# A change to a kernel

A Trainium2 kernel in Tile for eight cores. Each change is traced through the code before it is run; then its result is given, and at the end why.

## The inputs

From the reference program:

~~~python
D_MODEL = 1024
BATCH = 1
SEQ = 256
DEPTH = 2
GRID_W = 64
CTX_LEN = 256
HEAD_DIM = 64
ROPE_THETA = 10000.0
EPS = 1e-6
N_SUB = 3
N_MOD = 3 * N_SUB
D_FF = 2816
S5_WIDTH = D_MODEL // 2
S5_GROUP = 16
S5_GROUPS = S5_WIDTH // S5_GROUP
S5_STATE = 64
S5_MIN_STEP = 1e-3
S5_MAX_STEP = 1e-1
GA_HEADS = (D_MODEL // 2) // HEAD_DIM
GA_KV = GA_HEADS // 4
AB_IN = S5_WIDTH + (GA_HEADS + 2 * GA_KV) * HEAD_DIM
Q_BLOCK = 128
WIN_HEADS = D_MODEL // HEAD_DIM
WIN_KV = WIN_HEADS // 4
WINDOW = 128
WIN_BLOCK = 128
WIN_IN = (WIN_HEADS + 2 * WIN_KV) * HEAD_DIM
N_EVEN = (DEPTH + 1) // 2
N_ODD = DEPTH // 2
kernel_name = 'hybrid_s5_gqa_swa_macaron_dit'
_drawn_inputs = setup_float32
def setup_float32(seed: int = 0) -> dict:
    key = jax.random.key(0)
    ks = iter(jax.random.split(key, 32))
    f32 = jnp.float32
    def nrm(shape, scale):
        return scale * jax.random.normal(next(ks), shape, f32)
    d = D_MODEL
    g, p, hh = S5_GROUPS, S5_STATE, S5_GROUP
    return {
        'x': nrm((BATCH, SEQ, d), 1.0),
        'c': nrm((BATCH, d), 1.0),
        'ctx': nrm((BATCH, CTX_LEN, d), 1.0),
        'c_ctx': nrm((d,), 1.0),
        'mod_w': nrm((DEPTH, d, N_MOD * d), 0.5 * d ** -0.5),
        'mod_b': nrm((DEPTH, N_MOD * d), 0.01),
        'norm_g': 1.0 + nrm((DEPTH, N_SUB, d), 0.02),
        'ffn_wg': nrm((DEPTH, 2, d, D_FF), d ** -0.5),
        'ffn_wu': nrm((DEPTH, 2, d, D_FF), d ** -0.5),
        'ffn_wd': nrm((DEPTH, 2, D_FF, d), D_FF ** -0.5),
        'w_out': nrm((DEPTH, d, d), d ** -0.5),
        'qk_norm': 1.0 + nrm((DEPTH, 2, HEAD_DIM), 0.02),
        'ab_w_in': nrm((N_EVEN, d, AB_IN), d ** -0.5),
        's5_lam_re': -0.5 + nrm((N_EVEN, 2, g, p), 0.01),
        's5_lam_im': jnp.pi * jnp.arange(p, dtype=f32) + nrm((N_EVEN, 2, g, p), 0.01),
        's5_b_re': nrm((N_EVEN, 2, g, p, hh), (2 * hh) ** -0.5),
        's5_b_im': nrm((N_EVEN, 2, g, p, hh), (2 * hh) ** -0.5),
        's5_c_re': nrm((N_EVEN, 2, g, hh, p), p ** -0.5),
        's5_c_im': nrm((N_EVEN, 2, g, hh, p), p ** -0.5),
        's5_log_step': jax.random.uniform(next(ks), (N_EVEN, 2, g), f32,
                                          math.log(S5_MIN_STEP), math.log(S5_MAX_STEP)),
        's5_d': nrm((N_EVEN, S5_WIDTH), 1.0),
        's5_glu_w': nrm((N_EVEN, 2, S5_WIDTH, S5_WIDTH), S5_WIDTH ** -0.5),
        'win_w_in': nrm((N_ODD, d, WIN_IN), d ** -0.5),
        'win_sink': nrm((N_ODD, WIN_HEADS), 0.5),
    }
def setup_float32(seed=0):
    import zlib
    import numpy as np
    out = dict(_drawn_inputs(seed))
    spreads = {}
    factors = {'mod_b': 5.682,
     'norm_g': 8.0,
     'qk_norm': 8.0,
     's5_lam_re': 64.0,
     's5_lam_im': 37.736,
     's5_b_re': 51.808,
     's5_b_im': 53.976,
     's5_c_re': 53.112,
     's5_c_im': 55.536,
     's5_log_step': 42.336,
     'win_sink': 8.0}
    for name, (base, spread) in spreads.items():
        noise = np.random.default_rng([zlib.crc32(name.encode()), seed]).standard_normal(out[name].shape)
        drawn = base * np.exp(spread * noise) if base else spread * noise
        out[name] = jnp.asarray(drawn.astype(out[name].dtype))
    for name, factor in factors.items():
        out[name] = (out[name] * factor).astype(out[name].dtype)
    return out
def setup_inputs():
    return {k: jnp.asarray(v).astype(jnp.bfloat16) for k, v in setup_float32(0).items()}
~~~

## The kernel

This version passes the check below. Parts that the changes do not touch are left out, as marked.

~~~python
import math
import numpy as np
import ml_dtypes
from concourse import mybir
import concourse.bass as bass
AF = mybir.ActivationFunctionType
ALU = mybir.AluOpType
AX = mybir.AxisListType
BF = mybir.dt.bfloat16
F16 = mybir.dt.float16
F32 = mybir.dt.float32
I32 = mybir.dt.int32
PSUM = bass.MemoryType.PSUM
CORES = ("core_a", "core_b", "hbm")
GROUP = [list(range(8))]
EPS = 1e-6
CH = ((0, 128), (128, 128), (256, 96))
def input_shard_spec():
    return {
        "x": (None, CORES, None),
        "ctx": (None, CORES, None),
        "c": (None, CORES),
# ... lines 23 to 37 left out
def rope_tables():
    inv = 10000.0 ** (-np.arange(16, dtype=np.float32) / 16)
    n = np.arange(256)
    r, col = (n // 64).astype(np.float32), (n % 64).astype(np.float32)
    ang = np.concatenate([r[:, None] * inv, col[:, None] * inv], -1)
    cos, sin = np.cos(ang), np.sin(ang)
    c2 = np.concatenate([cos, cos], -1).reshape(2, 128, 64).transpose(1, 0, 2)
    s2 = np.concatenate([-sin, sin], -1).reshape(2, 128, 64).transpose(1, 0, 2)
    return np.ascontiguousarray(np.concatenate([c2, s2], 1).astype(np.float32))
class K:
    def __init__(self, tc, ins, outs):
        self.tc, self.nc, self.ins, self.out = tc, tc.nc, ins, outs[0]
        self.n = 0
    def nm(self, p):
        self.n += 1
        return f"{p}_{self.n}"
    def t(self, pool, shape, dtype, tag):
        return pool.tile(shape, dtype, tag=tag, name=self.nm(tag))
    def constants(self):
        nc, P = self.nc, self.cst
        kk = np.arange(128)
        m0 = np.where(kk[None, :] <= kk[:, None], 0.0, -1e30)
# ... lines 60 to 62 left out
        self.cb = P.tile([128, 384], BF, name="cb")
        self.idb = self.cb[:, 0:128]
        self.mask = self.cb[:, 128:384].rearrange("p (i k) -> p i k", i=2)
        self.id16 = P.tile([128, 128], F16, name="id16")
        self.ones = P.tile([128, 128], BF, name="ones")
        self.warm = P.tile([128, 1], F32, name="warm")
# ... lines 69 to 77 left out
        self.cf = P.tile([128, 320], F32, name="cf")
# ... lines 79 to 88 left out
        self.ch = P.tile([128, 1856], F16, name="ch")
        self.selI = self.ch[0:64, 0:960].rearrange("p (g c) -> p g c", g=4)
        self.selO = self.ch[:, 960:1856].rearrange("p (t c) -> p t c", t=8)
    def load_first(self):
        nc, P, ins = self.nc, self.cst, self.ins
        self.xin = self.t(self.hTp, [64, 1024], BF, "hk")
        self.cin = P.tile([128, 2], BF, name="cin")
        self.mbn = P.tile([72, 2, 128], BF, name="mbn")
        self.ngn = P.tile([48, 128], BF, name="ngn")
# ... lines 98 to 105 left out
    def load_small(self):
        nc, P, ins = self.nc, self.cst, self.ins
        self.lamn = P.tile([8, 2, 64], BF, name="lamn")
        self.lsn = P.tile([4, 2], BF, name="lsn")
        self.bn = P.tile([128, 2, 4, 16], BF, name="bn")
        self.cn = P.tile([64, 2, 2, 64], BF, name="cn")
        self.dB = P.tile([128, 64], BF, name="dB")
        self.qkb = P.tile([128, 2, 128], BF, name="qkb")
        self.sinkb = P.tile([128, 2], BF, name="sinkb")
        yield self.lsn[:], ins["s5_log_step"][0].rearrange("d g -> g d")
        yield self.lamn[0:4], ins["s5_lam_re"][0].rearrange("d g p -> g d p")
        yield self.lamn[4:8], ins["s5_lam_im"][0].rearrange("d g p -> g d p")
        yield self.cf[:], self.cf_d[:, :]
        for r, n in enumerate(("s5_c_re", "s5_c_im")):
            yield self.cn[:, r], ins[n][0].rearrange("d g h p -> (g h) d p")
        for r, n in enumerate(("s5_b_re", "s5_b_im")):
            for d in range(2):
                yield self.bn[d * 64:d * 64 + 64, r], ins[n][0, d].rearrange("g p h -> p g h")
        yield self.dB[:], ins["s5_d"].rearrange("o p -> (o p)").partition_broadcast(128)
        yield self.qkb[:].rearrange("p a b -> p (a b)"), ins["qk_norm"].rearrange("l a b -> (l a b)").partition_broadcast(128)
        yield self.sinkb[:], ins["win_sink"].rearrange("o h -> (o h)").partition_broadcast(128)
        yield self.ch[:], self.ch_d[:, :]
    def load_mod(self, l, j0, j1, step=12):
        for j in range(j0, j1, step):
            c = slice(j * 128, (j + step) * 128)
            yield self.modw[l][:, c], self.ins["mod_w"][l][:, c]
    def load_ffn(self, l, i):
        ins = self.ins
        wg = self.t(self.wff, [128, 8, 352], BF, "wg")
        wu = self.t(self.wff, [128, 8, 352], BF, "wu")
        wd = self.t(self.wff, [128, 3, 1024], BF, "wd")
        self.ff[l, i] = (wg, wu, wd)
        for w, n in ((wg, "ffn_wg"), (wu, "ffn_wu")):
            for k in (0, 4):
                yield w[:, k:k + 4], ins[n][l, i].rearrange("(k p) f -> p k f", p=128)[:, k:k + 4]
        for c, (o, n) in enumerate(CH):
            yield wd[0:n, c, :], ins["ffn_wd"][l, i][o:o + n]
    def load_mix(self, l):
        ins, pid = self.ins, self.pid
        w = self.t(self.wmx, [128, 8, 256], BF, "win")
        self.win[l] = w
        src = (ins["ab_w_in"] if l == 0 else ins["win_w_in"])[0]
        if l == 0:
            cols = ((0, 64, pid * 64), (64, 64, pid * 64 + 512), (128, 64, (pid // 4) * 64 + 1024), (192, 64, (pid // 4) * 64 + 1152))
        else:
            cols = ((0, 128, pid * 128), (128, 64, (pid // 2) * 64 + 1024), (192, 64, (pid // 2) * 64 + 1280))
        for o, m, st in cols:
            yield w[:, :, o:o + m], src[:, bass.ds(st, m)].rearrange("(k p) n -> p k n", p=128)
    def perm(self, src, c):
        return src.rearrange("(R c l) n -> c R l n", R=8, c=4)[c]
    def load_wout(self, l):
        w = self.t(self.wmx, [128, 8, 1024], BF, "wout")
        src = self.ins["w_out"][l]
        self.wout[l] = w
        n = 8 if l == 1 else 4
        for c in range(0, 8 - n):
            yield w[:, 4 + c, :], self.perm(src[512:1024], c)
        for k in range(0, n, 2):
            yield w[:, k:k + 2, :], src.rearrange("(k p) n -> p k n", p=128)[:, k:k + 2]
    def load_glu(self):
        w = self.wmx.tile([128, 2, 4, 512], BF, name="wglu")
        self.glu = w
        for z in range(2):
            for c in range(4):
                yield w[:, z, c, :], self.perm(self.ins["s5_glu_w"][0, z], c)
    def silu_c(self):
        nc, P = self.nc, self.cst
        t = P.tile([128, 2], F32, name="ct")
        a = P.tile([128, 2], F32, name="ca")
        self.cs = P.tile([128, 2], F16, name="cs")
        nc.scalar.activation(t[:], self.cin[:], AF.Tanh, scale=0.5)
        nc.vector.tensor_scalar(out=a[:], in0=t[:], scalar1=0.5, scalar2=0.5, op0=ALU.mult, op1=ALU.add)
        nc.vector.tensor_tensor(out=self.cs[:], in0=a[:], in1=self.cin[:], op=ALU.mult)
    def params(self):
        nc, P = self.nc, self.cst
        self.mbT = P.tile([128, 2, 72], F32, name="mbT")
        self.ngT = P.tile([128, 48], F32, name="ngT")
        ps = self.t(self.ps_mx, [128, 1024], BF, "mx")
        for l in range(2):
            nc.tensor.transpose(ps[:, l * 72:l * 72 + 72], self.mbn[:, l, :], self.idb[0:72, 0:72])
        nc.tensor.transpose(ps[:, 144:192], self.ngn[:], self.idb[0:48, 0:48])
        nc.vector.tensor_copy(self.mbT[:].rearrange("p l j -> p (l j)"), ps[:, 0:144])
        nc.vector.tensor_copy(self.ngT[:], ps[:, 144:192])
    def rope_params(self):
        nc, P = self.nc, self.cst
        V = nc.vector
        self.rA = P.tile([128, 2, 2, 2, 64], F32, name="rA")
        self.rB = P.tile([128, 2, 2, 2, 64], F32, name="rB")
        self.qkg = P.tile([128, 2, 2, 64], F32, name="qkg")
        self.sinkf = P.tile([128, 2], F32, name="sinkf")
        self.nsink = P.tile([128, 2], F32, name="nsink")
        V.tensor_copy(self.sinkf[:], self.sinkb[:])
        V.tensor_scalar(out=self.nsink[:], in0=self.sinkb[:], scalar1=-1.0, scalar2=None, op0=ALU.mult)
        q = self.qkb[:].rearrange("p l (a d) -> p l a d", a=2)
        V.tensor_scalar(out=self.qkg[:, :, 0], in0=q[:, :, 0], scalar1=0.125, scalar2=None, op0=ALU.mult)
        V.tensor_copy(self.qkg[:, :, 1], q[:, :, 1])
        yield 0, 0.1, 0, 9
        for l in range(2):
            for a in range(2):
                g = self.qkg[:, l, a]
                gs = g.rearrange("p (h j) -> p h j", h=2)
                nc.gpsimd.tensor_tensor(out=self.rA[:, l, a], in0=self.rope[:, 0:2, :],
                                in1=g.unsqueeze(1).to_broadcast([128, 2, 64]), op=ALU.mult)
                for h in range(2):
                    nc.gpsimd.tensor_tensor(out=self.rB[:, l, a, :, h * 32:h * 32 + 32],
                                    in0=self.rope[:, 2:4, h * 32:h * 32 + 32],
                                    in1=gs[:, 1 - h:2 - h, :].to_broadcast([128, 2, 32]), op=ALU.mult)
                yield 0, 0.1, 0, 9
    def mods(self, l, j0, j1):
        nc, tc = self.nc, self.tc
        nj = j1 - j0
        part = self.cst.tile([128, nj * 2], F32, name=self.nm("mpart"))
        for jb in range(j0, j1, 24):
# ... lines 219 to 222 left out
            if jb + 24 < j1:
                yield 0.9, 0, 0.3
        allp = self.t(self.tmp, [128, 1152], F32, "mall")[:, 0:nj * 16].rearrange("p (r j) -> p r j", r=8)
        with tc.collective(replica_groups=GROUP, shared_outs=[allp], sems=1, stream="mod") as cc:
            inc = cc.remote_dma_broadcast_einops(allp, part[:], remote_sem=cc.sems[0], repeat="R p k -> S p R k")
# ... lines 228 to 232 left out
        for i in range(3):
# ... lines 234 to 236 left out
            for s in (1, 0):
                G = self.cst.tile([128, 8], F32, name=f"G{l}{i}{s}")
                nc.vector.scalar_tensor_tensor(out=G[:], in0=m[:, b + 8:b + 16, s], scalar=1.0,
                                               in1=self.ngT[:, (l * 3 + i) * 8:(l * 3 + i) * 8 + 8], op0=ALU.add, op1=ALU.mult)
                gt = self.cst.tile([128, 8], F32, name=f"gt{l}{i}{s}")
                nc.vector.tensor_scalar(out=gt[:], in0=m[:, b + 16:b + 24, s], scalar1=16.0 if i != 1 else 1.0, scalar2=None, op0=ALU.mult)
                self.G[l, i, s], self.gt[l, i, s] = G, gt
        yield 0, 1.0, 0
    def init_x(self):
        nc = self.nc
        ps = self.t(self.ps_mx, [128, 1024], BF, "mx")
        for k in range(8):
            nc.tensor.transpose(ps[:, k * 64:k * 64 + 64], self.xin[:, k * 128:(k + 1) * 128], self.idb[0:64, 0:64])
        v = ps[:, 0:512].rearrange("p (k s t) -> p s k t", k=8, s=2)
        for s in (1, 0):
            nc.vector.tensor_copy(self.X[s][:], v[:, s])
    def newton(self, y, w, shape):
        nc = self.nc
        t = self.t(self.tmp, shape, F32, "nw_t%d" % shape[1])
        nc.vector.tensor_scalar(out=y[:].bitcast(I32), in0=w[:].bitcast(I32), scalar1=-0.5, scalar2=519526879.0, op0=ALU.mult, op1=ALU.add)
        for _ in range(2):
            nc.vector.tensor_tensor(out=t[:], in0=y[:], in1=y[:], op=ALU.mult)
            nc.vector.tensor_tensor(out=t[:], in0=t[:], in1=w[:], op=ALU.mult)
            nc.vector.scalar_tensor_tensor(out=y[:], in0=t[:], scalar=1.5, in1=y[:], op0=ALU.add, op1=ALU.mult)
    def norm_stat(self, s):
        nc = self.nc
        X = self.X[s]
        sq = self.t(self.tmp, [128, 8, 32], BF, f"sq{s}")
        nc.scalar.activation(sq[:], X[:], AF.Square)
        return sq
    def norm_rs(self, s, sq):
        nc = self.nc
        ps = self.t(self.ps_sm, [128, 512], F32, "sm")
        for k in range(8):
            nc.tensor.matmul(ps[:, 0:32], lhsT=self.ones[:], rhs=sq[:, k, :], start=(k == 0), stop=(k == 7))
        w = self.t(self.tmp, [128, 32], F32, f"nw_w{s}")
        y = self.t(self.tmp, [128, 32], F32, f"nw_y{s}")
        nc.vector.tensor_scalar(out=w[:], in0=ps[:, 0:32], scalar1=-0.5, scalar2=-0.5 * EPS, op0=ALU.mult, op1=ALU.add)
        self.newton(y, w, [128, 32])
        return y
    def times(self, out, x, y, axis):
        self.nc.vector.tensor_tensor(out=out, in0=x, in1=y.unsqueeze(axis).to_broadcast([128, 8, 32]), op=ALU.mult)
    def norm_send(self, s, l, i, xg):
        nc, tc = self.nc, self.tc
        h = self.t(self.tmp, [128, 8, 32], F16, f"h{s}")
        nc.vector.tensor_tensor(out=h[:], in0=xg[:], in1=self.modT[l][:, i * 24:i * 24 + 8, s].unsqueeze(2).to_broadcast([128, 8, 32]), op=ALU.add)
        hT = self.t(self.hTp, [128, 8, 8, 32], F16, f"hT{s}")
        with tc.collective(replica_groups=GROUP, shared_outs=[hT[:]], sems=1, stream=f"s{s}") as cc:
            inc = cc.remote_dma_broadcast_einops(hT[:], h[:], remote_sem=cc.sems[0], repeat="R p k t -> S p R k t")
            cc.wait_inc(cc.sems[0], inc, acquire=[hT[:]])
        self.hT[s] = hT
    def norm(self, s, l, i):
        sq = self.norm_stat(s)
        yield from self.wait(self.ev["mods", l, i])
        xg = self.t(self.tmp, [128, 8, 32], F32, f"xg{s}")
        self.times(xg[:], self.X[s][:], self.G[l, i, s][:], 2)
        yield 0, 0.35, 0.3
        y = self.norm_rs(s, sq)
        self.times(xg[:], xg[:], y[:], 1)
        self.norm_send(s, l, i, xg)
        yield 0.25, 2.0, 2.6, 6 - s
    def ffn(self, s, l, i):
        nc, tc = self.nc, self.tc
        yield from self.wait(self.ev["ffw", l, i // 2])
        hT = self.hT[s]
        wg, wu, wd = self.ff[l, i // 2]
# ... lines 303 to 315 left out
        src = self.t(self.rsp, [128, 8, 8, 32], F16, f"rs{s}")
        yield from self.wait(self.ev["mods", l, i])
        gt = self.gt[l, i, s]
        for mp in range(4):
# ... lines 320 to 342 left out
        X = self.X[s][:].rearrange("p k t -> p (k t)")
        nc.vector.tensor_tensor(out=X, in0=X, in1=ps[:, 0:256], op=ALU.add)
        yield 1.05, 0.35, 0.1
    def qk_norm(self, s, l, z, nq, nk, rope):
        nc = self.nc
        V = nc.vector
        nh = nq + nk
        tl = lambda dt, n: self.t(self.tmp, [128, 2, 3, 64], dt, f"{n}{s}")[:, :, 0:nh]
        sq = tl(F32, "qsq")
# ... lines 352 to 380 left out
    def proj_nat(self, s, l, hT, c0, n):
        nc = self.nc
        hk = self.t(self.hTp, [128, 8, 256], F16, "hk")
        nc.vector.tensor_copy(hk[:].rearrange("p k (R t) -> p k R t", R=8), hT[:].rearrange("p R k t -> p k R t"))
        ps = self.t(self.ps_mx, [128, 2, 256], F32, "mx")
        for i in range(2):
            for k in range(8):
                nc.tensor.matmul(ps[:, i, 0:n], lhsT=hk[:, k, i * 128:(i + 1) * 128], rhs=self.win[l][:, k, c0:c0 + n], start=(k == 0), stop=(k == 7))
        return ps
# ... lines 390 to 408 left out
    def p_transpose(self, s, dst, nt):
        nc = self.nc
        psp = self.t(self.ps_mx, [128, 8, 128], F16, "mx")
        for j in range(nt):
            nc.tensor.transpose(psp[:, j], self.p[s][:, j * 128:(j + 1) * 128], self.id16[:])
        nc.scalar.activation(dst, psp[:, 0:nt], AF.Copy)
    def mixer_ab(self, s):
# ... lines 416 to 418 left out
        for k in range(8):
            nc.tensor.matmul(psu[0:64, 0:256], lhsT=w[:, k, 0:64], rhs=hT[:, :, k, :], start=(k == 0), stop=(k == 7))
        u = self.t(self.tmp, [64, 256], F16, f"s5u{s}")
        nc.scalar.activation(u[:], psu[0:64, 0:256], AF.Copy)
        msrc = self.t(self.mxp, [128, 8, 32], F16, f"ms{s}")
        yield 1.05, 0, -0.5
        ps = self.proj_nat(s, 0, hT, 64, 192)
        z = self.t(self.tmp, [128, 2, 2, 64], F32, f"zwl{s}")
        nc.scalar.activation(z[:].rearrange("p i h d -> p i (h d)"), ps[:, :, 0:128], AF.Copy)
        base = 0 if s == 1 else 2
        nc.scalar.activation(self.v0[:, base:base + 2, 64:128], ps[:, :, 128:192], AF.Copy)
        yield 1.6, 0, 0
        ev = self.event("half", s)
        self.spawn(self.attention(s, z, msrc), ev)
        yield from self.s5(s, u, msrc)
        yield from self.wait(ev)
        cat = self.t(self.mxp, [128, 8, 32], F16, f"cat{s}")
        with tc.collective(replica_groups=GROUP, shared_outs=[cat[:]], sems=1, stream=f"s{s}") as cc:
# ... lines 437 to 440 left out
    def attention(self, s, z, msrc):
        nc = self.nc
        base = 0 if s == 1 else 2
        yield from self.qk_norm(s, 0, z[:], 1, 1, s == 0)
        o = self.qo[s]
        pst = self.t(self.ps_mx, [128, 1024], F16, "mx")
        for a in (1, 0):
            for i in range(2):
                nc.tensor.transpose(pst[0:64, (a * 2 + i) * 128:(a * 2 + i + 1) * 128], o[:, i, a, :], self.id16[:])
        qT = self.t(self.tmp, [64, 256], F16, f"qT{s}")
        nc.scalar.activation(self.k0[:, base * 128:base * 128 + 256], pst[0:64, 256:512], AF.Copy)
        nc.scalar.activation(qT[:], pst[0:64, 0:256], AF.Copy)
        yield 0.4, 0, 0.6
        if s == 1:
            self.event("kv").set()
        else:
            yield from self.wait(self.event("kv"))
        nk = 256 if s == 1 else 512
        nt = nk // 128
        pT = self.t(self.tmp, [128, 4, 256], F16, f"pT{s}")
        for i in range(2):
            pss = self.t(self.ps_mx, [128, 512], F32, "mx")
# ... lines 463 to 467 left out
        for j in range(nt):
            nc.tensor.matmul(pso[:, 0:256], lhsT=self.v0[:, j, :], rhs=pT[:, j], start=(j == 0), stop=(j == nt - 1))
        nc.scalar.activation(msrc[64:128].rearrange("p S t -> p (S t)"), pso[64:128, 0:256], AF.Copy)
        yield 0.5, 0, 0.4
    def reduce_angle(self, r, ang, k):
        V = self.nc.vector
        M = 12582912.0
        hi = 6.28125
        lo = 2 * math.pi - hi
        V.tensor_scalar(out=k, in0=ang, scalar1=1 / (2 * math.pi), scalar2=M, op0=ALU.mult, op1=ALU.add)
        V.tensor_scalar(out=k, in0=k, scalar1=M, scalar2=None, op0=ALU.subtract)
        V.scalar_tensor_tensor(out=r, in0=k, scalar=-hi, in1=ang, op0=ALU.mult, op1=ALU.add)
        V.scalar_tensor_tensor(out=r, in0=k, scalar=-lo, in1=r, op0=ALU.mult, op1=ALU.add)
        V.tensor_scalar(out=r, in0=r, scalar1=3.1415925, scalar2=-3.1415925, op0=ALU.min, op1=ALU.max)
    def cmul(self, outr, outi, ar, ai, br, bi, t1, t2, eng=None, neg=False):
        E = eng or self.nc.vector
        E.tensor_tensor(out=t1, in0=ar, in1=br, op=ALU.mult)
        E.tensor_tensor(out=t2, in0=ai, in1=bi, op=ALU.mult)
        E.tensor_tensor(out=outr, in0=t1, in1=t2, op=ALU.subtract)
        E.tensor_tensor(out=t1, in0=ar, in1=bi, op=ALU.mult)
        E.tensor_tensor(out=t2, in0=ai, in1=br, op=ALU.mult)
        if neg:
            E.tensor_scalar(out=t1, in0=t1, scalar1=-1.0, scalar2=None, op0=ALU.mult)
        E.tensor_tensor(out=outi, in0=t1, in1=t2, op=ALU.subtract if neg else ALU.add)
    def s5_setup(self):
        nc, P, T = self.nc, self.cst, self.tmp
        V, Q = nc.vector, nc.gpsimd
        f = lambda n, w: T.tile([128, w], F32, name="s5_" + n, tag="s5_" + n)[:]
        self.H = [P.tile([128, 2, 4, 32], F16, name=f"s5H{s}") for s in range(2)]
        Q.memset(self.H[1][:], 0.0)
        self.car = P.tile([128, 2, 4], F32, name="s5car")
        CLp = self.t(self.hTp, [128, 2, 4, 240], F16, "hk")
        Q.memset(CLp[:], 0.0)
        ls8 = T.tile([4, 2, 64], BF, name="ls8", tag="ls8")
        V.tensor_copy(ls8[:], self.lsn[:].unsqueeze(2).to_broadcast([4, 2, 64]))
        ps = self.t(self.ps_mx, [128, 1024], BF, "mx")
        nc.tensor.transpose(ps[:, 0:8], self.lamn[:].rearrange("g d p -> g (d p)"), self.idb[0:8, 0:8])
        nc.tensor.transpose(ps[:, 8:12], ls8[:].rearrange("g d p -> g (d p)"), self.idb[0:4, 0:4])
        for r in range(2):
            nc.tensor.transpose(ps[:, 64 + r * 64:128 + r * 64], self.cn[:, r].rearrange("q d p -> q (d p)"), self.idb[0:64, 0:64])
        re, im, dt = f("re", 4), f("im", 4), f("dt", 4)
        nc.scalar.activation(dt, ps[:, 8:12], AF.Exp)
        V.tensor_scalar(out=re, in0=ps[:, 0:4], scalar1=-1e-4, scalar2=None, op0=ALU.min)
        V.tensor_copy(im, ps[:, 4:8])
        C = T.tile([128, 2, 4, 16], F32, name="s5C", tag="s5C")
        V.tensor_copy(C[:].rearrange("p r g h -> p (r g h)"), ps[:, 64:192])
        a, b, th = f("a", 4), f("b", 4), f("th", 4)
        V.tensor_tensor(out=a, in0=re, in1=dt, op=ALU.mult)
        V.tensor_tensor(out=b, in0=im, in1=dt, op=ALU.mult)
        nc.scalar.activation(th, a, AF.Tanh, scale=0.5)
        k4, br = f("k4", 4), f("br", 4)
        self.reduce_angle(br, b, k4)
        yield 0, 1.5, 0.3, 9
        NE = 48
        ang, rd, kk, sn, cs, mg = (T.tile([128, 4, NE], F32, name=n, tag=n)[:] for n in ("s5ang", "s5rd", "s5kk", "s5sn", "s5cs", "s5mg"))
        E = self.s5e[:, 0:NE].unsqueeze(1).to_broadcast([128, 4, NE])
# ... lines 524 to 546 left out
        Q.tensor_tensor(out=em, in0=th, in1=t4, op=ALU.mult)
        Q.tensor_scalar(out=em, in0=em, scalar1=2.0, scalar2=None, op0=ALU.mult)
        Q.tensor_tensor(out=re, in0=re, in1=u4, op=ALU.mult)
        Q.tensor_tensor(out=im, in0=im, in1=u4, op=ALU.mult)
        Q.tensor_scalar(out=im, in0=im, scalar1=-1.0, scalar2=None, op0=ALU.mult)
        Q.tensor_tensor(out=h1, in0=h1, in1=h1, op=ALU.mult)
        Q.tensor_scalar(out=h1, in0=h1, scalar1=-2.0, scalar2=None, op0=ALU.mult)
        Q.tensor_scalar(out=c1, in0=h1, scalar1=1.0, scalar2=None, op0=ALU.add)
        Q.tensor_tensor(out=xr, in0=em, in1=c1, op=ALU.mult)
        Q.tensor_tensor(out=xr, in0=xr, in1=h1, op=ALU.add)
        Q.tensor_scalar(out=em, in0=em, scalar1=1.0, scalar2=None, op0=ALU.add)
        Q.tensor_tensor(out=xi, in0=em, in1=s1, op=ALU.mult)
        fr, fi = f("fr", 4), f("fi", 4)
        self.cmul(fr, fi, xr, xi, re, im, u5, v4, eng=Q)
        Bb = T.tile([128, 2, 4, 16], F32, name="s5Bb", tag="s5Bb")
        b1 = T.tile([128, 2, 4, 16], F32, name="s5b1", tag="s5b1")
        sh = [128, 4, 16]
        frb, fib = fr.unsqueeze(2).to_broadcast(sh), fi.unsqueeze(2).to_broadcast(sh)
        self.cmul(Bb[:, 0], Bb[:, 1], self.bn[:, 0], self.bn[:, 1], frb, fib, b1[:, 0], b1[:, 1], eng=Q)
        Brep = T.tile([128, 2, 4, 8, 16], F16, name="s5Brep", tag="pT1")
        Q.tensor_copy(Brep[:].rearrange("p r g t h -> p (r g) t h"), Bb[:].rearrange("p r g h -> p (r g) h").unsqueeze(2).to_broadcast([128, 8, 8, 16]))
        dsc = T.tile([128, 4, 16], F32, name="s5dsc", tag="s5dsc")
        Q.tensor_tensor(out=dsc[:], in0=self.dB[:].rearrange("p (g h) -> p g h", h=16),
                        in1=self.s5e[:, 48:64].unsqueeze(1).to_broadcast([128, 4, 16]), op=ALU.mult)
        V.tensor_tensor(out=cs, in0=cs, in1=cs, op=ALU.mult)
        V.tensor_scalar(out=cs, in0=cs, scalar1=-2.0, scalar2=1.0, op0=ALU.mult, op1=ALU.add)
        pr, pi = (T.tile([128, 4, 16], F32, name=n, tag=n)[:] for n in ("s5pr", "s5pi"))
        V.tensor_tensor(out=pr, in0=cs[:, :, 0:16], in1=mg[:, :, 0:16], op=ALU.mult)
        V.tensor_tensor(out=pi, in0=sn[:, :, 0:16], in1=mg[:, :, 0:16], op=ALU.mult)
        yield 0, 0.9, 0, 9
        CL = P.tile([128, 2, 4, 128], F16, name="s5CY")
        t1, t2 = (T.tile([128, 2, 8, 16], F32, name=n, tag=n)[:, 0] for n in ("s5t10", "s5t20"))
        v3 = lambda x: x.rearrange("p (t h) -> p t h", h=16)
        for g in range(4):
            pw = lambda src: src[:, g, 8:16].unsqueeze(2).to_broadcast([128, 8, 16])
            hb = lambda r: C[:, r, g].unsqueeze(1).to_broadcast([128, 8, 16])
            self.cmul(v3(CL[:, 0, g]), v3(CL[:, 1, g]), hb(0), hb(1), pw(pr), pw(pi), t1, t2, neg=True)
            yield 0, 1.4, 0, 9
        self.CY = CL
        BL = T.tile([128, 2, 4, 8, 16], F16, name="s5BL", tag="pT0")
        for g in range(4):
            pw = lambda src: src[:, g, 0:8].unsqueeze(2).to_broadcast([128, 8, 16])
            hb = lambda r: Bb[:, r, g].unsqueeze(1).to_broadcast([128, 8, 16])
            self.cmul(BL[:, 0, g], BL[:, 1, g], hb(0), hb(1), pw(pr), pw(pi), t1, t2)
            yield 0, 1.2, 0, 9
        m8 = lambda x: x.rearrange("p r g c -> p (r g) c")
        V.tensor_copy(m8(CLp[0:64, :, :, 112:240]), m8(CL[0:64]))
        V.tensor_copy(m8(CLp[64:128, :, :, 0:128]), m8(CL[64:128]))
        yield 0, 0.6, 0, 9
        Kl = T.tile([128, 4, 240], F16, name="s5Kl", tag="s5Kl")
        self.M = P.tile([128, 4, 128], F16, name="s5M")
        for half in range(2):
            pk = self.t(self.ps_mx, [128, 2, 256], F32, "mx")
            for g2_ in range(2):
                g = half * 2 + g2_
                for r in range(2):
                    nc.tensor.matmul(pk[:, g2_, 0:240], lhsT=Brep[:, r, g].rearrange("p t h -> p (t h)"), rhs=CLp[:, r, g], start=(r == 0), stop=(r == 1))
            hs = slice(half * 2, half * 2 + 2)
            nc.scalar.activation(Kl[:, hs], pk[:, :, 0:240], AF.Copy)
            V.tensor_tensor(out=Kl[:, hs, 112:128], in0=dsc[:, hs], in1=pk[:, :, 112:128], op=ALU.add)
            yield 0, 0.2, 0, 9
        for tau in range(8):
            sl = slice(tau * 16, tau * 16 + 16)
            Q.dma_start(out=self.M[sl], in_=Kl[sl, :, (7 - tau) * 16:(7 - tau) * 16 + 128])
        pb = self.t(self.ps_mx, [128, 2, 4, 128], F16, "mx")
        for r in range(2):
            for g in range(4):
                nc.tensor.transpose(pb[:, r, g], BL[:, r, g].rearrange("p t h -> p (t h)"), self.id16[:])
        self.BLT = P.tile([128, 2, 4, 128], F16, name="s5BLT")
        nc.scalar.activation(self.BLT[:], pb[:], AF.Copy)
        self.rot = P.tile([128, 2, 4, 32], F32, name="s5rot")
        self.unr = P.tile([128, 2, 4, 32], F32, name="s5unr")
        for i, src in enumerate((cs, sn)):
            Q.tensor_copy(self.unr[:, i], src[:, :, 16:48])
            V.tensor_copy(self.rot[0:64, i], src[0:64, :, 16:48])
            V.tensor_copy(self.rot[64:128, i], src[64:128, :, 16:48][:, :, ::-1])
        self.r8t = P.tile([128, 2, 4, 32], F32, name="s5r8t")
        self.r8 = P.tile([128, 4], F32, name="s5r8")
# ... lines 625 to 629 left out
    def s5(self, s, u, msrc):
        nc, T = self.nc, self.tmp
        V = nc.vector
        yield from self.wait(self.event("s5"))
        pU = self.t(self.ps_mx, [128, 4, 32], F32, "mx")
        for g in range(4):
            for tau in range(8):
                nc.tensor.matmul(pU[:, g], lhsT=self.selI[:, g, 112 - 16 * tau:240 - 16 * tau], rhs=u[:, tau::8], start=(tau == 0), stop=(tau == 7))
        U = self.t(T, [128, 4, 32], F16, f"s5U{s}")
# ... lines 639 to 641 left out
        for r in range(2):
            for g in range(4):
                nc.tensor.matmul(pX[:, r, g], lhsT=self.BLT[:, r, g], rhs=U[:, g], start=True, stop=True)
        t1 = self.t(T, [128, 2, 4, 32], F32, f"s5t1{s}")
        t2 = self.t(T, [128, 2, 4, 32], F32, f"s5t2{s}")
        z = self.t(T, [128, 2, 4, 32], F32, f"s5z{s}")
        fl = lambda a: a.rearrange("p g c -> p (g c)")
        def by(tab, i):
            return tab[:, i:i + 1].rearrange("p r g c -> p r (g c)").to_broadcast([128, 2, 128])
        w = lambda a: a[:].rearrange("p r g c -> p r (g c)")
        V.tensor_tensor(out=w(t1), in0=w(pX), in1=by(self.rot, 0), op=ALU.mult)
        V.tensor_tensor(out=w(t2), in0=w(pX), in1=by(self.rot, 1), op=ALU.mult)
        for r, op in ((0, ALU.add), (1, ALU.subtract)):
            V.tensor_tensor(out=z[0:64, r], in0=t1[0:64, r], in1=t2[0:64, 1 - r], op=op)
            V.tensor_tensor(out=z[64:128, r, :, ::-1], in0=t1[64:128, r], in1=t2[64:128, 1 - r], op=op)
        yield 0.25, 1.6, 0
        if s == 0:
            yield from self.wait(self.event("car"))
            cr = self.t(T, [128, 2, 4], F32, f"s5cr{s}")
            V.tensor_tensor(out=cr[:], in0=self.car[:], in1=self.r8[:].unsqueeze(1).to_broadcast([128, 2, 4]), op=ALU.mult)
# ... lines 662 to 664 left out
        V.tensor_tensor_scan(out=f2(y), data0=f2(self.r8t), data1=f2(z), initial=0.0, op0=ALU.mult, op1=ALU.add)
        V.tensor_tensor(out=w(t1), in0=w(y), in1=by(self.unr, 0), op=ALU.mult)
        V.tensor_tensor(out=w(t2), in0=w(y), in1=by(self.unr, 1), op=ALU.mult)
        H = self.H[s]
        yield 0, 1.4, 0
        for r, op in ((0, ALU.subtract), (1, ALU.add)):
            V.tensor_tensor(out=H[0:64, r, :, 1:32], in0=t1[0:64, r, :, 0:31], in1=t2[0:64, 1 - r, :, 0:31], op=op)
            V.tensor_tensor(out=H[64:128, r, :, 0:31][:, :, ::-1], in0=t1[64:128, r, :, 0:31], in1=t2[64:128, 1 - r, :, 0:31], op=op)
            if s == 1:
                V.tensor_tensor(out=self.car[:, r], in0=t1[:, r, :, 31], in1=t2[:, 1 - r, :, 31], op=op)
        if s == 1:
            V.tensor_copy(self.H[0][0:64, :, :, 0], self.car[0:64])
            V.tensor_copy(self.H[0][64:128, :, :, 31], self.car[64:128])
            self.event("car").set()
        yield 0, 1.0, 0
        pY = self.t(self.ps_mx, [128, 4, 32], F32, "mx")
# ... lines 681 to 699 left out
    def mix_out(self, s, l):
# ... lines 701 to 722 left out
        t = self.t(self.tmp, [128, 8, 32], F32, f"xg{s}")
        yield from self.wait(self.ev["mods", l, 1])
        self.times(t[:], ps[:, 0:256].rearrange("p (k t) -> p k t", k=8), self.gt[l, 1, s][:], 2)
        nc.vector.tensor_tensor(out=self.X[s][:], in0=self.X[s][:], in1=t[:], op=ALU.add)
# ... lines 727 to 743 left out
    def mixer_win(self):
# ... lines 745 to 754 left out
        for a in (2, 0, 1):
            for i in range(2):
                nc.tensor.transpose(pst[0:64, (a * 2 + i) * 128:(a * 2 + i + 1) * 128], o[:, i, a, :], self.id16[:])
        qT = self.t(self.tmp, [64, 512], F16, "qT1")
        nc.scalar.activation(self.k1[:, 256:512], pst[0:64, 512:768], AF.Copy)
        nc.vector.tensor_copy(qT[:], pst[0:64, 0:512])
        yield 0.6, 0.5, 0.2
        yield from self.wait(self.event("kv1"))
        pT = [self.t(self.tmp, [128, 4, 256], F16, f"pT{h}") for h in range(2)]
        evs = []
        for h in range(2):
            ev = self.event("head", h)
            self.spawn(self.win_head(h, qT, pT), ev)
            evs.append(ev)
        for ev in evs:
            yield from self.wait(ev)
        pso = self.t(self.ps_mx, [128, 512], F32, "mx")
        for h in range(2):
            vs = slice(64, 192) if h == 0 else slice(0, 128)
            for j in range(4):
                nc.tensor.matmul(pso[:, 0:256], lhsT=self.v1[:, j, vs], rhs=pT[h][:, j], start=(h == 0 and j == 0), stop=(h == 1 and j == 3))
        msrc = self.t(self.mxp, [128, 8, 32], F16, f"ms{s}")
        nc.scalar.activation(msrc[:].rearrange("p S t -> p (S t)"), pso[:, 0:256], AF.Copy)
# ... lines 778 to 783 left out
    def win_head(self, h, qT, pT):
        nc = self.nc
        for i in range(2):
            pss = self.t(self.ps_mx, [128, 512], F32, "mx")
            nc.tensor.matmul(pss[:], lhsT=qT[:, (h * 2 + i) * 128:(h * 2 + i + 1) * 128], rhs=self.k1[:], start=True, stop=False)
            mc = 256 + (1 - i) * 128
            nc.tensor.matmul(pss[:, mc:mc + 128], lhsT=self.idb, rhs=self.mask[:, i], start=False, stop=True)
            yield from self.softmax_tile(h, pss[:], 512, sink=h)
            self.p_transpose(h, pT[h][:, :, i * 128:(i + 1) * 128], 4)
            yield 0.3, 0, 0.6
    def final(self):
        nc, tc = self.nc, self.tc
        xb = self.t(self.tmp, [128, 8, 32], BF, "sq0")
        nc.vector.tensor_copy(xb[:], self.X[0][:])
        ps = self.t(self.ps_mx, [32, 8, 128], BF, "mx")
        for k in range(8):
            nc.tensor.transpose(ps[:, k], xb[:, k], self.idb[:])
        mine = self.t(self.tmp, [32, 1024], BF, "pT0")
        every = self.t(self.big, [128, 9216], BF, "big")[0:32, 0:8192].rearrange("p (r f) -> p r f", r=8)
        nc.vector.tensor_copy(mine[:], ps[:].rearrange("p k f -> p (k f)"))
# ... lines 804 to 807 left out
    def run(self):
        nc, tc = self.nc, self.tc
        self.ff, self.win, self.wout = {}, {}, {}
        self.G, self.gt, self.rcv, self.cat = {}, {}, {}, {}
        with tc.sbuf_pool(name="cst", bufs=1) as self.cst, tc.sbuf_pool(name="wmx", bufs=1) as self.wmx, \
                tc.sbuf_pool(name="wff", bufs=2) as self.wff, tc.sbuf_pool(name="tmp", bufs=1) as self.tmp, \
                tc.sbuf_pool(name="tm2", bufs=2) as self.tm2, tc.sbuf_pool(name="big", bufs=1) as self.big, \
                tc.sbuf_pool(name="hTp", bufs=1) as self.hTp, tc.sbuf_pool(name="rsp", bufs=1) as self.rsp, \
                tc.sbuf_pool(name="mxp", bufs=1) as self.mxp, \
                tc.tile_pool(name="pfg", bufs=1, space=PSUM) as self.ps_fg, tc.tile_pool(name="pfd", bufs=2, space=PSUM) as self.ps_fd, \
                tc.tile_pool(name="pmx", bufs=3, space=PSUM) as self.ps_mx, tc.tile_pool(name="psm", bufs=1, space=PSUM) as self.ps_sm:
            ms = tc.manual_schedule(engines={mybir.EngineType.PE, mybir.EngineType.Activation, mybir.EngineType.DVE, mybir.EngineType.SP})
            ms.__enter__()
            P = self.cst
            self.modw = {}
            self.modw[0] = self.t(self.big, [128, 9216], BF, "big")
            self.modT = [P.tile([128, 72, 2], F32, name=f"modT{l}") for l in range(2)]
            self.X = [P.tile([128, 8, 32], F32, name=f"X{s}") for s in range(2)]
            self.k0 = P.tile([64, 512], F16, name="k0")
            self.k1 = P.tile([64, 512], F16, name="k1")
            self.v0 = P.tile([128, 4, 128], F16, name="v0")
            self.v1 = P.tile([128, 4, 192], F16, name="v1")
            self.pid = nc.sync.partition_id()
            self.hT, self.qo, self.p = {}, {}, {}
            self.ev, self.heap, self.seq, self.counts = {}, [], 0, {}
            self.pe_free = self.dve_free = self.now = 0.0
            self.constants()
            self.load_first()
            self.silu_c()
            self.first = self.load_ffn(0, 0)
            for _ in range(2):
                d, src = next(self.first)
                nc.sync.dma_start(out=d, in_=src)
            for d, src in self.load_small():
                nc.gpsimd.dma_start(out=d, in_=src)
            nc.gpsimd.memset(self.v0[:], 0.0)
            nc.gpsimd.memset(self.v1[:], 0.0)
            for l in range(2):
                for i in range(3):
                    self.event("mods", l, i)
                    self.event("ffw", l, i // 2)
            self.spawn(self.startup())
            while self.heap:
                self.tick()
            assert not [k for k, e in self.ev.items() if not e.on], [k for k, e in self.ev.items() if not e.on]
            self.final()
            ms.__exit__(None, None, None)
    def loads(self, gen):
        for dst, src in gen:
            self.nc.sync.dma_start(out=dst, in_=src)
    def event(self, *key):
        if key not in self.ev:
            self.ev[key] = Event(self)
        return self.ev[key]
    def wait(self, ev):
        while not ev.on:
            yield ev
    def count(self, *key):
        self.counts[key] = self.counts.get(key, 0) + 1
        if self.counts[key] == 2:
            self.event(*key).set()
    def spawn(self, gen, done=None, at=None, prio=0):
        self.push(self.now if at is None else at, gen, done, prio)
    def push(self, t, gen, done, prio=0):
        self.seq += 1
        self.heap.append((prio, self.seq, t, gen, done))
    def tick(self):
        first = min(e[2] for e in self.heap)
        horizon = max(first, self.pe_free)
        ready = [x for x in self.heap if x[2] <= horizon]
        bg = [x for x in ready if x[0] == 9]
        e = min(bg) if bg and self.dve_free <= self.pe_free + 0.5 else min(ready)
        self.heap.remove(e)
        prio, _, t, gen, done = e
        self.now = max(self.now, t)
        r = next(gen, None)
        if r is None:
            if done is not None:
                done.set(t)
        elif isinstance(r, Event):
            r.parked.append((gen, done, prio))
        else:
            pe, dve, lat, *p = r
            if pe:
                self.pe_free = t = max(t, self.pe_free) + pe
            if dve:
                self.dve_free = t = max(t, self.dve_free) + dve
            self.push(t + lat, gen, done, p[0] if p else 0)
    def startup(self):
        nc = self.nc
        V = nc.vector
        V.tensor_copy(self.id16[:], self.idb)
        m0 = self.mods(0, 0, 24)
        next(m0)
        for _ in self.issue([next(self.first), next(self.first)], 2):
            pass
        self.init_x()
        sq = {s: self.norm_stat(s) for s in (1, 0)}
        self.params()
        y = {}
        xg = {}
        for s in (1, 0):
            y[s] = self.norm_rs(s, sq[s])
            xg[s] = self.t(self.tmp, [128, 8, 32], F32, f"xg{s}")
            self.times(xg[s][:], self.X[s][:], y[s][:], 1)
        bg = self.s5_setup()
        next(bg), next(bg)
        for _ in m0:
            pass
        for s in (1, 0):
            self.times(xg[s][:], xg[s][:], self.G[0, 0, s][:], 2)
            self.norm_send(s, 0, 0, xg[s])
        self.ev["mods", 0, 0].set()
        self.spawn(self.loader())
        next(bg), next(bg), next(bg)
        self.spawn(bg, self.event("s5"), at=0.0, prio=9)
        self.spawn(self.rope_params(), self.event("rope"), at=6.0, prio=9)
        self.spawn(self.mods_rest(), at=4.0)
        self.spawn(self.stream_c(), at=3.0)
        self.spawn(self.stream_l(), at=3.1, prio=6)
        yield 0, 0, 0
    def mods_rest(self):
        yield from self.wait(self.event("modB"))
        yield from self.mods(0, 24, 72)
        self.ev["mods", 0, 1].set()
        self.ev["mods", 0, 2].set()
        self.event("modw1").set()
        yield from self.wait(self.event("modC"))
        yield from self.mods(1, 0, 72)
        for i in range(3):
            self.ev["mods", 1, i].set()
    def issue(self, gen, n):
        items = list(gen)
        for j in range(0, len(items), n):
            a = items[j][0]
            while len(a.shape) > 2:
                a = a[:, 0]
            self.nc.scalar.activation(a[0:1, 0:1], self.ones[0:1, 0:1], AF.Copy)
            for d, src in items[j:j + n]:
                self.nc.sync.dma_start(out=d, in_=src)
            yield 0, 0, 1.7 * n, 1
    def loader(self):
        yield from self.issue(self.first, 3)
        self.ev["ffw", 0, 0].set()
        yield from self.issue(self.load_mod(0, 24, 72), 1)
        self.event("modB").set()
        yield from self.issue(self.load_mix(0), 2)
        self.event("win", 0).set()
        yield from self.issue(self.load_glu(), 3)
        yield from self.issue(self.load_wout(0), 2)
        yield from self.issue(self.load_ffn(0, 1), 2)
        self.ev["ffw", 0, 1].set()
        yield from self.wait(self.event("modw1"))
        self.modw[1] = self.t(self.big, [128, 9216], BF, "big")
        yield from self.issue(self.load_mod(1, 0, 72), 1)
        self.event("modC").set()
        yield from self.wait(self.event("ffn", 0, 0))
        yield from self.issue(self.load_ffn(1, 0), 2)
        self.ev["ffw", 1, 0].set()
        yield from self.wait(self.event("mixed"))
        yield from self.issue(self.load_mix(1), 2)
        self.event("win", 1).set()
        yield from self.wait(self.event("wout", 0, 0))
        yield from self.issue(self.load_wout(1), 2)
        self.event("woutl1").set()
        yield from self.wait(self.event("ffn", 0, 1))
        yield from self.issue(self.load_ffn(1, 1), 2)
        self.ev["ffw", 1, 1].set()
    def stream_c(self):
        yield from self.ffn(1, 0, 0)
        yield from self.norm(1, 0, 1)
        yield from self.wait(self.event("win", 0))
        yield from self.wait(self.event("s5"))
        yield from self.wait(self.event("rope"))
        yield from self.mixer_ab(1)
        yield from self.mix_out(1, 0)
# ... lines 984 to 987 left out
        yield from self.norm(1, 1, 1)
        yield from self.wait(self.event("win", 1))
        yield from self.win_kv()
    def stream_l(self):
        yield from self.ffn(0, 0, 0)
        yield from self.norm(0, 0, 1)
        yield from self.wait(self.event("win", 0))
        yield from self.wait(self.event("s5"))
        yield from self.wait(self.event("rope"))
        yield from self.mixer_ab(0)
        self.event("mixed").set()
        yield from self.mix_out(0, 0)
        yield from self.norm(0, 0, 2)
# ... lines 1001 to 1003 left out
        yield from self.norm(0, 1, 1)
        yield from self.wait(self.event("win", 1))
        yield from self.mixer_win()
        yield from self.wait(self.event("woutl1"))
        yield from self.mix_out(0, 1)
        yield from self.norm(0, 1, 2)
        yield from self.ffn(0, 1, 2)
class Event:
    def __init__(self, k):
        self.k, self.on, self.parked = k, False, []
    def set(self, t=None):
        self.on = True
        for gen, done, prio in self.parked:
            self.k.push(self.k.now if t is None else max(t, self.k.now), gen, done, prio)
        self.parked = []
def kernel(tc, ins, outs):
    K(tc, ins, outs).run()
~~~

## The check

Each version is built for the chip and then run in the instruction-level simulator with its race detector on. The run must end, and the outputs must be finite and agree with the reference within bounds. A version can fail by a data race, a semaphore race, a deadlock, NaN or inf, wrong values, a read of memory that it has not written, or a refusal by the build. The simulator fills memory that was never written with NaN and refuses most reads of bytes that still belong to an earlier tile. Tile gives a tile its slot at its first write; tiles of one tag take their slots in the order in which the code first writes them, while other ready work may be reordered; a deadlock over slots is found when the kernel is built.

## Change 1, to the kernel above

~~~diff
--- before.py
+++ after.py
@@ -493,11 +493,8 @@
         nc, P, T = self.nc, self.cst, self.tmp
         V, Q = nc.vector, nc.gpsimd
         f = lambda n, w: T.tile([128, w], F32, name="s5_" + n, tag="s5_" + n)[:]
-        self.H = [P.tile([128, 2, 4, 32], F16, name=f"s5H{s}") for s in range(2)]
-        Q.memset(self.H[1][:], 0.0)
         self.car = P.tile([128, 2, 4], F32, name="s5car")
-        CLp = self.t(self.hTp, [128, 2, 4, 240], F16, "hk")
-        Q.memset(CLp[:], 0.0)
+        CLp = self.CLp
         ls8 = T.tile([4, 2, 64], BF, name="ls8", tag="ls8")
         V.tensor_copy(ls8[:], self.lsn[:].unsqueeze(2).to_broadcast([4, 2, 64]))
         ps = self.t(self.ps_mx, [128, 1024], BF, "mx")
@@ -576,6 +573,7 @@
         yield 0, 0.9, 0, 9
         CL = P.tile([128, 2, 4, 128], F16, name="s5CY")
         t1, t2 = (T.tile([128, 2, 8, 16], F32, name=n, tag=n)[:, 0] for n in ("s5t10", "s5t20"))
+        t3, t4_ = (T.tile([128, 2, 8, 16], F32, name=n, tag=n)[:, 0] for n in ("s5t11", "s5t21"))
         v3 = lambda x: x.rearrange("p (t h) -> p t h", h=16)
         for g in range(4):
             pw = lambda src: src[:, g, 8:16].unsqueeze(2).to_broadcast([128, 8, 16])
@@ -584,11 +582,14 @@
             yield 0, 1.4, 0, 9
         self.CY = CL
         BL = T.tile([128, 2, 4, 8, 16], F16, name="s5BL", tag="pT0")
-        for g in range(4):
+        for g in (2, 3, 0, 1):
             pw = lambda src: src[:, g, 0:8].unsqueeze(2).to_broadcast([128, 8, 16])
             hb = lambda r: Bb[:, r, g].unsqueeze(1).to_broadcast([128, 8, 16])
-            self.cmul(BL[:, 0, g], BL[:, 1, g], hb(0), hb(1), pw(pr), pw(pi), t1, t2)
-            yield 0, 1.2, 0, 9
+            if g >= 2:
+                self.cmul(BL[:, 0, g], BL[:, 1, g], hb(0), hb(1), pw(pr), pw(pi), t3, t4_, eng=Q)
+            else:
+                self.cmul(BL[:, 0, g], BL[:, 1, g], hb(0), hb(1), pw(pr), pw(pi), t1, t2)
+                yield 0, 1.2, 0, 9
         m8 = lambda x: x.rearrange("p r g c -> p (r g) c")
         V.tensor_copy(m8(CLp[0:64, :, :, 112:240]), m8(CL[0:64]))
         V.tensor_copy(m8(CLp[64:128, :, :, 0:128]), m8(CL[64:128]))
@@ -838,10 +839,14 @@
             for _ in range(2):
                 d, src = next(self.first)
                 nc.sync.dma_start(out=d, in_=src)
-            for d, src in self.load_small():
+            self.small = self.load_small()
+            for _ in range(10):
+                d, src = next(self.small)
                 nc.gpsimd.dma_start(out=d, in_=src)
-            nc.gpsimd.memset(self.v0[:], 0.0)
-            nc.gpsimd.memset(self.v1[:], 0.0)
+            self.H = [P.tile([128, 2, 4, 32], F16, name=f"s5H{s}") for s in range(2)]
+            self.CLp = self.t(self.rsp, [128, 2, 4, 240], F16, "rr0")
+            for t in (self.v0, self.v1, self.H[1], self.CLp):
+                nc.vector.memset(t[:], 0.0)
             for l in range(2):
                 for i in range(3):
                     self.event("mods", l, i)
@@ -904,22 +909,19 @@
         self.init_x()
         sq = {s: self.norm_stat(s) for s in (1, 0)}
         self.params()
-        y = {}
-        xg = {}
         for s in (1, 0):
-            y[s] = self.norm_rs(s, sq[s])
-            xg[s] = self.t(self.tmp, [128, 8, 32], F32, f"xg{s}")
-            self.times(xg[s][:], self.X[s][:], y[s][:], 1)
+            y = self.norm_rs(s, sq[s])
+            xg = self.t(self.tmp, [128, 8, 32], F32, f"xg{s}")
+            self.times(xg[:], self.X[s][:], y[:], 1)
+            for _ in m0:
+                pass
+            self.times(xg[:], xg[:], self.G[0, 0, s][:], 2)
+            self.norm_send(s, 0, 0, xg)
+        self.ev["mods", 0, 0].set()
         bg = self.s5_setup()
-        next(bg), next(bg)
-        for _ in m0:
-            pass
-        for s in (1, 0):
-            self.times(xg[s][:], xg[s][:], self.G[0, 0, s][:], 2)
-            self.norm_send(s, 0, 0, xg[s])
-        self.ev["mods", 0, 0].set()
+        for _ in range(4):
+            next(bg)
         self.spawn(self.loader())
-        next(bg), next(bg), next(bg)
         self.spawn(bg, self.event("s5"), at=0.0, prio=9)
         self.spawn(self.rope_params(), self.event("rope"), at=6.0, prio=9)
         self.spawn(self.mods_rest(), at=4.0)
@@ -949,6 +951,7 @@
     def loader(self):
         yield from self.issue(self.first, 3)
         self.ev["ffw", 0, 0].set()
+        yield from self.issue(self.small, 4)
         yield from self.issue(self.load_mod(0, 24, 72), 1)
         self.event("modB").set()
         yield from self.issue(self.load_mix(0), 2)
~~~

### Trace

Step 1. Hunks in order.
- `s5_setup` head: the tiles of `self.H` and the `CLp` allocation (hTp, tag `hk`) with its two GpSimd memsets leave; `CLp = self.CLp`.
- After `t1, t2`: scratch `t3, t4_`, pool tmp, tags `s5t11`, `s5t21`, [128,2,8,16] F32.
- The BL loop order becomes 2, 3, 0, 1; groups 2 and 3 go to GpSimd with `t3, t4_` and no yield.
- `run`: ten items of `load_small` are issued on the GpSimd queue; the rest stay in `self.small`. `H` is allocated here, `CLp` moves to rsp tag `rr0`, and the zero fills move to VectorE.
- `startup`: per-stream norm, draining of `m0` and send in one loop; then four `next(bg)` instead of five.
- `loader`: `issue(self.small, 4)` after the first FFN weights.

Step 2. Which ten items are loaded early? `load_small` yields `lsn` 1, `lamn[0:4]` 2, `lamn[4:8]` 3, `cf` 4, `cn` 5 and 6, `bn` 7 to 10 (two r by two d), `dB` 11, `qkb` 12, `sinkb` 13, `ch` 14. `range(10)` stops exactly after `bn`. Four items remain: `dB`, `qkb`, `sinkb`, `ch`. The count matches `issue(self.small, 4)`, one batch.

Step 3. The zero fills. `v0`, `v1`, `H[1]` and `CLp` are F16 SBUF tiles, a legal VectorE memset. They are written in `run` before any task is spawned, so before every reader. `H[0]` is filled in columns 1 to 31 (lower half) and 0 to 30 (upper half), and the ends come from `self.car`, as before. These close.

Step 4. The GpSimd part of BL. Inputs `Bb`, `pr`, `pi` are SBUF F32, outputs are F16 in SBUF, and no PSUM operand appears, which the Trainium skill page "GPSIMD Engine Reference" requires. `Bb` is produced on GpSimd and each core works on its own 16 partitions of an elementwise op, so that page's warning about partitions written by a different core does not bite. `pr`/`pi` come from VectorE and Tile adds the wait. The tags `s5t11` and `s5t21` are those that `s5` takes for s=1 as [128,2,4,32] F32, which is 1024 bytes, equal to 2·8·16·4 = 1024. No growth. `s5(1,...)` waits on the event `s5`, so its tiles are first written after these are finished in trace order. All four groups of BL are written before `pb` reads them. This closes.

Step 5. The startup loop. For s=1, `norm_rs`, `times`, then `for _ in m0: pass` runs `mods(0,0,24)` to its end, which sets `self.G[0,0,1]` and `self.G[0,0,0]`; `params()` has already written `ngT` and `mbT`. For s=0 the generator is exhausted and the inner loop does nothing. `xg1` and `xg0` have separate tags, and `nw_y` likewise. `norm_send` reads `self.modT[0]`, written by `mods` in lines partly left out, as before. This closes.

Step 6. Who reads the four deferred tiles, and when? `ch` is read through `selI` in `s5`, behind the event `s5`. `qkb` and `sinkb` are read in `rope_params`, spawned at 6.0. `dB` is read in `s5_setup`:
`Q.tensor_tensor(out=dsc[:], in0=self.dB[:].rearrange(...), in1=self.s5e[:, 48:64]..., op=ALU.mult)`
It stands before `yield 0, 0.9, 0, 9`. Is the load of `dB` traced before that line?

Step 7. Running `bg` by hand. Next 1 ends at `yield 0, 1.5, 0.3, 9`. Lines 524 to 546 are left out and may hold h yields. The `dsc` line then runs in next number 2+h. For h = 0, 1 or 2 it lies inside the four `next(bg)` calls of `startup`, and `self.spawn(self.loader())` comes only after them. The DMA into `dB` does not exist in program order at that point.

Step 8. Could a larger h save it? After `startup` spawns, the heap holds loader (prio 0, t 0), bg (prio 9, t 0) and tasks at 3.0, 3.1, 4.0, 6.0. In `tick`, horizon is 0 and `dve_free` 0 <= `pe_free` 0 + 0.5, so `bg` is chosen ahead of the loader: next 5. The loader's first act is `issue(self.first, 3)`. `load_ffn` gives 2+2+3 = 7 items; two went in `run`, two in `startup`, three remain, one batch, `yield 0, 0, 5.1, 1`. It resumes at 5.1 and only then reaches `issue(self.small, 4)`. If next 5 costs 1.4, the following `bg` turns fall near 1.4, 2.8 and 4.2, since `stream_c` and `stream_l` park on `ffw` and `mods_rest` parks on `modB`. So roughly nexts 5 to 8 also precede the load. Only about seven hidden yields in 23 left-out lines could put the `dsc` read after it.

Step 9. What does the read meet? Nothing else writes `dB` earlier: its only writes are the one-element ACT Copy in `issue` and the DMA, both traced later. Tile's dependencies follow program order, so the read gets no RAW edge; the later writes only get WAR edges after it. The tile also has no slot at that read, since a slot is given at the first write. Previously the whole of `load_small` was issued in `run`, which supplied the edge. The bytes are unwritten at the `dsc` read, and they would feed `Kl[:, hs, 112:128]` and `self.M` if execution went on.

Step 10. `qkb` and `sinkb`. The loader resumes at 5.1 and `rope_params` is eligible from 6.0; `pe_free` is still 0 while both streams are parked, so the horizon does not jump past 6.0 first. The load is traced first. This closes, apart from the left-out costs of `bg` steps, which cannot order a task at 6.0 ahead of one at 5.1 with `pe_free` 0.

Step 11. `CLp` on tag `rr0`, bufs=1. It is last read by the `pk` matmuls late in `s5_setup`. An `rr0` tile of `ffn` whose first write is traced before those reads would wait on a slot held by later work on an in-order engine. The `ffn` lines holding that tag are left out, so this stays unresolved.

Step 12. Ranking. The read of `self.dB` by GpSimd before any write is traced is met first and follows from the printed scheduling for any plausible number of hidden yields. It is a read of memory never written; NaN further on would be its consequence. The slot question on `rr0` is only possible. The forecast is failure by the unwritten read.

Verdict before the run: it reads memory that it has not written, or goes out of bounds (chance of passing: 4 in 100).

### Result

The version read memory that it had not written, or went out of bounds.

~~~text
concourse.bass_interp.WorkerFailure: Worker process crashed during simulation: 1 (exit code 1), 2 (exit code 1), 3 (exit code 1), 4 (exit code 1), 6 (exit code 1), 8 (exit code 1)
Worker 1 raised RuntimeError: Attempt to read data for sbuf tensor dB_183 (id: 35) accessed memory that's uninitialized
(The other workers' errors are in this exception's `raised`, and on stderr.)
~~~

## Trying a fix

Steps 7 to 9 found this: the message's sbuf tensor `dB_183` is `self.dB`, read by the `dsc` product before its deferred load. `range(10)` set it off. The load must be traced before `s5_setup`; an eleventh early item supplies that and leaves three items deferred.

~~~diff
--- before.py
+++ after.py
@@ -841,5 +841,5 @@
                 nc.sync.dma_start(out=d, in_=src)
             self.small = self.load_small()
-            for _ in range(10):
+            for _ in range(11):
                 d, src = next(self.small)
                 nc.gpsimd.dma_start(out=d, in_=src)
~~~

Item eleven is `dB`, so its DMA precedes the `dsc` read and Tile adds the wait. The loader then issues `qkb`, `sinkb` and `ch` in one batch at 5.1, before `rope_params` at 6.0. No tile grows. The remaining risk is `CLp` on `rr0`: a left-out `ffn` line may write that tag before the last `pk` read, which could deadlock. The tag likely belongs to stream 0, which runs later. Chance of passing: 80 in 100.

The patched version passed the check.

The pass confirms that issuing `dB` in `run` cures the fault; the patched version was not run on a chip. It adds only that load's order and gives up deferring `dB`, while `qkb`, `sinkb` and `ch` stay late. The load need only be traced before the `dsc` line, not before all of `s5_setup`: moving the `dsc` product behind a wait for the load would be another place. That `rr0` belongs to stream 0 was guessed at left-out lines; the pass shows no deadlock, not the owner.

## Why change 1 failed

The rule is the settled behaviour of Tile: dependencies follow the order in which the code is traced, so a read gets no wait for a write traced later. Before the change, `for d, src in self.load_small()` in `run` issued all fourteen items ahead of every reader.

A chip would be harmed (not run): it would take whatever SBUF holds, and `dsc` enters `Kl` and then `self.M`, so the S5 output would be wrong.

The trace in hindsight. The forecast was right. Steps 2, 6 and 7 decided it, and they hold: the item count, the reader in `s5_setup`, and the loader spawned only after four `next(bg)`.

Step 8 rested on a guess, "If next 5 costs 1.4", and on yields in left-out lines. Its bound recounts well: with nexts 5 to 8 before 5.1, a read in next 2+h needs h of at least 7 to come later. The message settles that the read came first.

Step 11 left open the slot `rr0` for `CLp`. The patched version keeps that placement and passes, so no fault shows there in the simulator. Step 10's order for `qkb` and `sinkb` rests on the modelled times 5.1 and 6.0, not on an event. The patched version keeps it and passes, but an event set after the small loads, with a wait for it in `rope_params`, would make that order explicit.

To carry over. When a batch of loads is split and its tail moved into a later scheduled task, count the generator's items. For each deferred tile, check that its first reader is traced after the load itself, at the point where the task really issues it.
